# A change to a kernel

A Trainium2 kernel in Tile. Each change is traced through the code before it is run; then its result is given, and at the end why.

## The inputs

From the reference program:

~~~python
D_MODEL = 2048
BATCH = 1
SEQ = 256
DEPTH = 1
HEAD_DIM = 128
N_HEADS_DIFF = 6
N_HEADS_MOBA = 4
N_HEADS_DIL = 6
N_SELF_HEADS = N_HEADS_DIFF + N_HEADS_MOBA + N_HEADS_DIL
W_DIFF = N_HEADS_DIFF * HEAD_DIM
W_MOBA = N_HEADS_MOBA * HEAD_DIM
W_DIL = N_HEADS_DIL * HEAD_DIM
MIX_WIDTH = W_DIFF + W_MOBA + W_DIL
DIFF_QK_DIM = HEAD_DIM // 2
Q_BLOCK = 128
MOBA_BLOCK = 256
MOBA_TOPK = 3
MOBA_Q_CHUNK = 64
DIL_PAIRS = ((128, 1), (512, 4), (2048, 16))
DIL_BLOCK = 128
N_BUCKETS = 32
REL_MAX_DIST = 2048
N_MEM = 256
N_MEM_HEADS = 4
MEM_WIDTH = N_MEM_HEADS * HEAD_DIM
D_FF = 5632
CONV_WIDTH = 3
NORM_EPS = 1e-6
NEG_INF = -1e30
kernel_name = 'hybrid_diff_moba_dilated_trunk'
_drawn_inputs = setup_inputs
def setup_inputs(seed: int = 0) -> dict:
    key = jax.random.key(seed)
    ks = jax.random.split(key, 19)
    f32 = jnp.float32
    def w(k, shape, fan_in):
        return jax.random.normal(k, shape, f32) * fan_in ** -0.5
    def gain(k, shape):
        return 1.0 + 0.02 * jax.random.normal(k, shape, f32)
    return {
        'x': jax.random.normal(ks[0], (BATCH, SEQ, D_MODEL), f32),
        'mem': jax.random.normal(ks[1], (BATCH, N_MEM, D_MODEL), f32),
        'w_in': w(ks[2], (DEPTH, D_MODEL, 3 * MIX_WIDTH), D_MODEL),
        'w_out': w(ks[3], (DEPTH, MIX_WIDTH, D_MODEL), MIX_WIDTH),
        'g_mix': gain(ks[4], (DEPTH, D_MODEL)),
        'diff_lambda': 0.1 * jax.random.normal(ks[5], (DEPTH, 4, DIFF_QK_DIM), f32),
        'diff_subln': gain(ks[6], (DEPTH, HEAD_DIM)),
        'rel_bias_table': 0.3 * jax.random.normal(ks[7], (N_BUCKETS, N_SELF_HEADS), f32),
        'g_cross': gain(ks[8], (DEPTH, D_MODEL)),
        'g_mem': gain(ks[9], (DEPTH, D_MODEL)),
        'w_cq': w(ks[10], (DEPTH, D_MODEL, MEM_WIDTH), D_MODEL),
        'w_ckv': w(ks[11], (DEPTH, D_MODEL, 2 * MEM_WIDTH), D_MODEL),
        'w_co': w(ks[12], (DEPTH, MEM_WIDTH, D_MODEL), MEM_WIDTH),
        'g_ffn': gain(ks[13], (DEPTH, D_MODEL)),
        'w_up': w(ks[14], (DEPTH, D_MODEL, 2 * D_FF), D_MODEL),
        'conv_w': w(ks[15], (DEPTH, CONV_WIDTH, D_FF), CONV_WIDTH),
        'conv_b': 0.01 * jax.random.normal(ks[16], (DEPTH, D_FF), f32),
        'w_down': w(ks[17], (DEPTH, D_FF, D_MODEL), D_FF),
        'g_final': gain(ks[18], (D_MODEL,)),
    }
def setup_inputs(seed=0):
    import zlib
    import numpy as np
    out = dict(_drawn_inputs(seed))
    spreads = {}
    factors = {'g_mix': 3.32,
     'diff_subln': 5.417,
     'g_cross': 8.0,
     'g_mem': 8.0,
     'g_ffn': 4.043,
     'conv_b': 28.277,
     'g_final': 8.083}
    for name, (base, spread) in spreads.items():
        noise = np.random.default_rng([zlib.crc32(name.encode()), seed]).standard_normal(out[name].shape)
        drawn = base * np.exp(spread * noise) if base else spread * noise
        out[name] = __import__('jax').numpy.asarray(drawn.astype(out[name].dtype))
    for name, factor in factors.items():
        out[name] = (out[name] * factor).astype(out[name].dtype)
    return out
~~~

## The kernel

This version passes the check below.

~~~python
import math
from contextlib import ExitStack
import numpy as np
import concourse.bass as bass
import concourse.tile as tile
from concourse import mybir
from concourse.masks import make_identity
from concourse._compat import with_exitstack
F32 = mybir.dt.float32
F32R = mybir.dt.float32r
AF = mybir.ActivationFunctionType
ALU = mybir.AluOpType
AX = mybir.AxisListType
P = 128
D = 2048
S = 256
NT = 2
KD = D // P
HA, HB, HC = 6, 4, 6
NH = HA + HB + HC
DFF = 5632
KF = DFF // P
CW = 3
NMH = 4
MW = NMH * P
NBUCK = 32
EPS = 1e-6
NEG = -1.0e30
LAM_INIT = 0.8 - 0.6 * math.exp(-0.3 * 0)
HALF = 1024
NRAW = 4
NSPLIT = 5
LEAD = 4
NACC = 5
MIX, MEM, CROSS, FFN = range(4)
BUCKET_AT = list(range(17)) + [22, 30, 40, 54, 73, 99, 134, 182, 246]
RL = 384
def bias_constants():
    dist = 255 - np.arange(RL)
    bucket = np.searchsorted(np.array(BUCKET_AT), np.maximum(dist, 0), side="right") - 1
    onehot = np.zeros((NBUCK, RL), np.float32)
    onehot[bucket, np.arange(RL)] = dist >= 0
    add = np.full((NH, RL), NEG, np.float32)
    add[: HA + HB, dist >= 0] = 0.0
    times = (dist <= 128).astype(int) + (dist % 4 == 0) + (dist % 16 == 0)
    seen = (dist >= 0) & (times > 0)
    add[HA + HB :, seen] = np.log(times[seen].astype(np.float64)).astype(np.float32)
    return onehot, add
@with_exitstack
def trunk(ctx, tc, x, mem, gains, w_in, w_out, diff_lambda, rel_bias_table, w_cq, w_ckv, w_co, w_up, conv, w_down,
          g_final, onehot, biasadd, out):
    nc = tc.nc
    PE, DVE, ACT, POOL, SP = nc.tensor, nc.vector, nc.scalar, nc.gpsimd, nc.sync
    PSUM = bass.MemoryType.PSUM
    cst = ctx.enter_context(tc.tile_pool(name="cst", bufs=1))
    wpool = ctx.enter_context(tc.tile_pool(name="wpool", bufs=1))
    tmp = ctx.enter_context(tc.tile_pool(name="tmp", bufs=1))
    buf0 = ctx.enter_context(tc.tile_pool(name="buf0", bufs=1))
    psum = ctx.enter_context(tc.tile_pool(name="psum", bufs=1, space=PSUM))
    dram = ctx.enter_context(tc.tile_pool(name="dram", bufs=1, space=bass.MemoryType.DRAM))
    att_ctx = ExitStack()
    buf1 = att_ctx.enter_context(tc.tile_pool(name="buf1", bufs=1))
    head_ctx = ExitStack()
    pools = {"att": head_ctx.enter_context(tc.tile_pool(name="heads", bufs=1))}
    ctx.enter_context(tc.manual_schedule())
    def acc_tile():
        return psum.tile([P, 512], F32, tag="acc", name="acc", bufs=NACC)
    def at_tile():
        return psum.tile([P, 512], F32, tag="at", name="at", bufs=8 - NACC)
    turn = [0]
    def any_tile():
        turn[0] += 1
        return (acc_tile if turn[0] % 8 < NACC else at_tile)()
    def small(n, name, bufs=4):
        return tmp.tile([P, n], F32, tag=f"sm_{name}", name=name, bufs=bufs)
    class Piece:
        def __init__(self, srcs, mm, extra=None):
            self.srcs, self.mm, self.extra = srcs, mm, extra
            self.raw = None
            self.parts = [None, None]
    pieces = []
    def wsrc(w, row0, nk, col0, ncol):
        pitch = w.shape[-1]
        return bass.AP(tensor=w.tensor, offset=w.offset + row0 * pitch + col0,
                       ap=[[pitch, P], [P * pitch, nk], [1, ncol]])
    def new_raw(p):
        if p.raw is None:
            p.raw = wpool.tile([P, 2 * HALF], F32, tag="raw", name="raw", bufs=NRAW)
    def load(p):
        new_raw(p)
        at = 0
        for src in p.srcs:
            n = 1
            for _, c in src.ap[1:]:
                n *= c
            dst = p.raw[:, at:at + n]
            if len(src.ap) == 3:
                dst = dst.rearrange("p (k n) -> p k n", k=src.ap[1][1])
            SP.dma_start(dst, src)
            at += n
        assert at == 2 * HALF
    def load_half(p, h):
        new_raw(p)
        src = p.srcs[0]
        k = src.ap[1][1] // 2
        half = bass.AP(tensor=src.tensor, offset=src.offset + h * k * src.ap[1][0],
                       ap=[list(src.ap[0]), [src.ap[1][0], k], list(src.ap[2])])
        SP.dma_start(p.raw[:, h * HALF:(h + 1) * HALF].rearrange("p (k n) -> p k n", k=k), half)
    def split_hi(p, h):
        hi = wpool.tile([P, HALF], F32R, tag="hi", name="hi", bufs=NSPLIT)
        lo = wpool.tile([P, HALF], F32R, tag="lo", name="lo", bufs=NSPLIT)
        ACT.copy(hi, p.raw[:, h * HALF:(h + 1) * HALF])
        p.parts[h] = (hi, lo)
        if p.extra is not None and h == 0:
            p.extra[0]()
    def split_lo(p, h):
        hi, lo = p.parts[h]
        DVE.tensor_tensor(lo, p.raw[:, h * HALF:(h + 1) * HALF], hi.bitcast(F32), op=ALU.subtract)
        if p.extra is not None and h == 0:
            p.extra[1]()
    pre, post = {}, {}
    def before(i, f):
        pre.setdefault(i, []).append(f)
    def after(i, f):
        post.setdefault(i, []).append(f)
    def now():
        return 2 * len(pieces)
    cur = [0]
    gT = cst.tile([P, 4 * KD + 1], F32, name="gT")
    ACT.dma_start(gT, gains)
    subg = gT[:, 4 * KD:]
    mhalf = cst.tile([P, 1], F32, name="mhalf")
    POOL.memset(mhalf, -0.5)
    ones = cst.tile([P, 1], F32, name="ones")
    POOL.memset(ones, 1.0)
    ident = cst.tile([P, P], F32, name="ident")
    make_identity(nc, ident)
    ACT.copy(small(1, "first", 1), mhalf)
    xT = cst.tile([P, KD, S], F32, name="xT")
    def rstd_of(ss, n, width, r=None):
        ms = small(width, f"ms{width}")
        DVE.tensor_scalar(ms, ss, 1.0 / n, EPS, op0=ALU.mult, op1=ALU.add)
        if r is None:
            r = small(width, f"rstd{width}")
        POOL.tensor_tensor(r, ms, mhalf.to_broadcast([P, width]) if width > 1 else mhalf, op=ALU.pow)
        return r
    def high(src, g, dst, k):
        ACT.activation(dst()[:, k, :S], src, AF.Copy, scale=gT[:, g * KD + k:g * KD + k + 1])
    def low(src, g, dst, k):
        DVE.scalar_tensor_tensor(dst()[:, k, S:], src, gT[:, g * KD + k:g * KD + k + 1], dst()[:, k, :S].bitcast(F32),
                                 op0=ALU.mult, op1=ALU.subtract)
    def put(i, src, g, dst, k):
        for j in range(2):
            after(i, lambda j=j: high(src(k + j), g, dst, k + j))
            before(i + 1, lambda j=j: low(src(k + j), g, dst, k + j))
    def xblock(k):
        return xT[:, k, :]
    rcol, rrow = {}, {}
    squares = {}
    def square_part(i, key, c, src):
        st = {}
        def square():
            tag, bufs = ("v", 2) if key == "x" else ("sq", 1) if c else ("sqsum", 2)
            st["t"] = t = pools["att"].tile([P, NT, 512], F32, tag=tag, name="sq", bufs=bufs).rearrange("p t n -> p (t n)")
            if not c:
                squares[key] = t
            ACT.activation(t, src(), AF.Square)
        after(i, square)
        if c:
            before(i + 1, lambda: DVE.tensor_tensor(squares[key], squares[key], st["t"], op=ALU.add))
    def norm_factors(i, key):
        st = {}
        def fold():
            q = squares[key]
            for n in (2 * S, S):
                DVE.tensor_tensor(q[:, :n], q[:, :n], q[:, n:2 * n], op=ALU.add)
        def total():
            st["s"] = at_tile()
            for t in range(NT):
                PE.matmul(st["s"][:, t:t + 1], squares[key][:, t * P:(t + 1) * P], ones, start=True, stop=True)
        def column():
            rcol[key] = tmp.tile([P, 2], F32, name=f"rcol_{key}")
            rstd_of(st["s"][:, :2], D, 2, rcol[key])
        def turn():
            st["p"] = at_tile()
            for t in range(NT):
                PE.matmul(st["p"][:, t * P:(t + 1) * P], rcol[key][:, t:t + 1].to_broadcast([P, P]), ident,
                          start=True, stop=True)
        def row():
            rrow[key] = tmp.tile([P, S], F32, tag="rrow", name="rrow", bufs=2)
            ACT.copy(rrow[key], st["p"][:, :S])
        before(i, fold)
        after(i, total)
        before(i + 1, column)
        after(i + 2, turn)
        after(i + 3, row)
    def square_sum(src, acc, n=512):
        junk = tmp.tile([P, 512], mybir.dt.bfloat16, tag="junk", name="junk", bufs=1)
        ACT.activation(junk[:, :n], src, AF.Square, accum_out=acc)
    def sources(w, ks, col0, ncol):
        srcs, at = [], 0
        while at < len(ks):
            n = 1
            while at + n < len(ks) and ks[at + n] == ks[at] + n:
                n += 1
            srcs.append(wsrc(w, ks[at] * P, n, col0, ncol))
            at += n
        return srcs
    def wstat_chunk(w, col0, src, evac, korder=tuple(range(KD)), bank=acc_tile, wide=True):
        accs = [None] * 4
        last = len(korder) // 4 - 1
        def mm(pi):
            def f(p, h):
                hi, lo = (a.rearrange("p (k n) -> p k n", k=2) for a in p.parts[h])
                if pi == 0 and h == 0:
                    accs[:] = [bank() for _ in range(4)]
                def high(n, j):
                    i = 4 * pi + 2 * h + j
                    w, x = hi[:, j, n * P:(n + 1) * P], src()[:, korder[i], :]
                    if wide:
                        PE.matmul(accs[n], w, x, start=(i == 0), stop=False)
                    else:
                        PE.matmul(accs[n][:, :S], w, x[:, :S], start=(i == 0), stop=False)
                        PE.matmul(accs[n][:, :S], w, x[:, S:], start=False, stop=False)
                def low(n, j):
                    i = 4 * pi + 2 * h + j
                    PE.matmul(accs[n][:, :S], lo[:, j, n * P:(n + 1) * P], src()[:, korder[i], :S], start=False,
                              stop=(i == len(korder) - 1))
                if cur[0] <= 2:
                    for f in (high, low):
                        for j in range(2):
                            for n in range(4):
                                f(n, j)
                    return
                for n in range(4):
                    for j in range(2):
                        high(n, j)
                        low(n, j)
                    if pi == last and h == 1:
                        evac(n, accs[n])
            return f
        for pi in range(last + 1):
            pieces.append(Piece(sources(w, korder[4 * pi:4 * pi + 4], col0, 512), mm(pi)))
    def astat_chunk(w, col0, ncol, src, evac, korder):
        accs = [None] * NT
        nk = 2 * HALF // ncol
        nkh = nk // 2
        last = len(korder) // nk - 1
        def mm(pi):
            def f(p, h):
                hi, lo = (a.rearrange("p (k n) -> p k n", k=nkh) for a in p.parts[h])
                for t in range(NT):
                    if pi == 0 and h == 0:
                        accs[t] = acc_tile()
                    o = accs[t][:, :ncol]
                    for j in range(nkh):
                        i = nk * pi + nkh * h + j
                        k = korder[i]
                        xh = src()[:, k, t * P:(t + 1) * P]
                        xl = src()[:, k, S + t * P:S + (t + 1) * P]
                        PE.matmul(o, xh, hi[:, j, :], start=(i == 0), stop=False)
                        PE.matmul(o, xh, lo[:, j, :], start=False, stop=False)
                        PE.matmul(o, xl, hi[:, j, :], start=False, stop=(i == len(korder) - 1))
                    if pi == last and h == 1:
                        evac(t, o)
            return f
        for pi in range(last + 1):
            pieces.append(Piece(sources(w, korder[pi * nk:(pi + 1) * nk], col0, ncol), mm(pi)))
    def merge(a):
        t = tmp.tile([P, S], F32, tag="mg", name="mg", bufs=4)
        ACT.copy(t, a[:, S:])
        DVE.tensor_tensor(t, a[:, :S], t, op=ALU.add)
        return t
    def turned(a):
        return a.rearrange("p (t n) -> p t n", t=2)[:, :, ::-1]
    def merge_to(n, place, a, scale, key, wait=0, order=lambda a: a):
        m = merge(a)
        before(cur[0] + 1 + wait + n // 2,
               lambda: DVE.scalar_tensor_tensor(place(), order(m), scale, order(rrow[key]), op0=ALU.mult,
                                                op1=ALU.mult))
    def high_low(hi, lo, x, scale=1.0):
        ACT.activation(hi, x, AF.Copy, scale=scale)
        DVE.scalar_tensor_tensor(lo, x, scale, hi.bitcast(F32), op0=ALU.mult, op1=ALU.subtract)
    qT, kT, vN = {}, {}, {}
    hT = {}
    mixed = {}
    cross = {}
    lam = small(1, "lam", 1)
    bias_dram = dram.tile([NH, RL], F32, name="bias_dram")
    BT = {}
    def load_bias(h):
        BT[h] = pools["att"].tile([P, S], F32, tag="bias", name="bias", bufs=4)
        src = bass.AP(tensor=bias_dram.tensor, offset=bias_dram.offset + h * RL, ap=[[1, P], [1, S]])
        SP.dma_start(BT[h], src)
    def store_high(h, dst, o, scale=1.0):
        ACT.activation(dst[:, h, :S], o, AF.Copy, scale=scale)
    def store_low(h, dst, o, scale=1.0):
        DVE.scalar_tensor_tensor(dst[:, h, S:], o, scale, dst[:, h, :S].bitcast(F32), op0=ALU.mult,
                                 op1=ALU.subtract)
    SEG = (slice(0, P), slice(P, 3 * P))
    def products(out, a, b, first=True, last=True):
        for i, (u, w) in enumerate(((0, 0), (0, 1), (1, 0))):
            PE.matmul(out, a[u], b[w], start=first and i == 0, stop=last and i == 2)
    def spare(n):
        return mixed["t"][:, HA + 2 * (n % 2):HA + 2 * (n % 2) + 2, :]
    def parts_high(n, h):
        for j, x in enumerate((qT[h], kT[h])):
            o = P * (1 - j)
            ACT.copy(spare(n)[:, j, o:S], x[:, o:])
    def parts_low(n, h):
        for j, x in enumerate((qT[h], kT[h])):
            o = P * (1 - j)
            DVE.tensor_tensor(spare(n)[:, j, S + o:], x[:, o:], spare(n)[:, j, o:S].bitcast(F32),
                              op=ALU.subtract)
    def scores(n, h, lo=0, hi=P):
        sp = at_tile()
        PE.matmul(sp[:, SEG[0]], qT[h][lo:hi, :P], kT[h][lo:hi, :P], start=True, stop=True)
        w = spare(n)[lo:hi]
        products(sp[:, SEG[1]], [w[:, 0, u * S + P:(u + 1) * S] for u in range(2)],
                 [w[:, 1, u * S:(u + 1) * S] for u in range(2)])
        return sp
    def biased(sp, b, nm):
        s = pools["att"].tile([P, RL], F32, tag="s", name="s", bufs=3)
        m = small(2, "m")
        for t, bt in enumerate((b[:, P:], b)):
            DVE.tensor_tensor_reduce(out=s[:, SEG[t]], in0=sp[:, SEG[t]], in1=bt, scale=1.0, scalar=-3.0e38,
                                     op0=ALU.add, op1=ALU.max, accum_out=m[:, t:t + 1])
        DVE.tensor_scalar_mul(nm, m, -1.0)
        return s
    def exps(s, nm, l):
        for t in range(2):
            ACT.activation(s[:, SEG[t]], s[:, SEG[t]], AF.Exp, bias=nm[:, t:t + 1], accum_out=l[:, t:t + 1])
    def transposed(s):
        pt = at_tile()
        for j in range(3):
            PE.transpose(pt[:, j * P:(j + 1) * P], s[:, j * P:(j + 1) * P], ident)
        return pt
    def copied(pt):
        t = pools["att"].tile([P, RL], F32, tag="pt", name="pt", bufs=4)
        ACT.copy(t.rearrange("p (j n) -> p j n", j=3), pt[:, :3 * P].rearrange("p (j n) -> p j n", j=3)[:, :, ::-1])
        return t
    def set_in(st, key, f):
        st[key] = f()
    def plain_head(i, n, h, v, vcol, ipv=0):
        st = {}
        def softmax():
            st["nm"], st["l"] = small(2, "nm"), small(2, "l2")
            st["s"] = biased(st["sp"], BT[h], st["nm"])
        def normal():
            r = small(2, "r2")
            DVE.reciprocal(r, st["l"])
            for t in range(2):
                DVE.tensor_scalar_mul(st["s"][:, SEG[t]], st["s"][:, SEG[t]], r[:, t:t + 1])
        def pv():
            pt, vv = st["pt"], vN[v]
            st["o"] = o = at_tile()
            c = slice(vcol * P, (vcol + 1) * P)
            PE.matmul(o[:, :S], vv[:, 0, c], pt[:, :S], start=True, stop=False)
            PE.matmul(o[:, P:S], vv[:, 1, c], pt[:, S:3 * P], start=False, stop=True)
        after(i - 1, lambda: parts_high(n, h))
        before(i, lambda: parts_low(n, h))
        after(i, lambda: set_in(st, "sp", lambda: scores(n, h)))
        before(i + 1, softmax)
        after(i + 1, lambda: exps(st["s"], st["nm"], st["l"]))
        before(i + 2, normal)
        after(i + 3, lambda: set_in(st, "tp", lambda: transposed(st["s"])))
        after(i + 4, lambda: set_in(st, "pt", lambda: copied(st["tp"])))
        j = max(i + 5, ipv)
        after(j, pv)
        after(j + 1, lambda: store_high(h, mixed["t"], st["o"][:, :S]))
        before(j + 2, lambda: store_low(h, mixed["t"], st["o"][:, :S]))
    def diff_head(i, n, h, v, vcol):
        st = {}
        def score():
            st["sp"] = [scores(n, h, 64 * c, 64 * c + 64) for c in range(2)]
        def softmax():
            st["nm"], st["l"] = small(4, "nm4"), small(4, "l4")
            st["s"] = [biased(st["sp"][c], BT[h], st["nm"][:, 2 * c:2 * c + 2]) for c in range(2)]
        def exp():
            for c in range(2):
                exps(st["s"][c], st["nm"][:, 2 * c:2 * c + 2], st["l"][:, 2 * c:2 * c + 2])
        def normal():
            r, rl = small(4, "r4"), small(2, "rl")
            DVE.reciprocal(r, st["l"])
            DVE.tensor_scalar_mul(rl, r[:, 2:], lam)
            s0, s1 = st["s"]
            for t in range(2):
                DVE.tensor_scalar_mul(s1[:, SEG[t]], s1[:, SEG[t]], rl[:, t:t + 1])
            for t in range(2):
                DVE.scalar_tensor_tensor(s0[:, SEG[t]], s0[:, SEG[t]], r[:, t:t + 1], s1[:, SEG[t]],
                                         op0=ALU.mult, op1=ALU.subtract)
        def pv():
            pt, vv = st["pt"], vN[v]
            st["o"] = o = at_tile()
            c = slice(vcol * P, (vcol + 1) * P)
            PE.matmul(o[:, :P], pt[:, :P], vv[:, 0, c], start=True, stop=True)
            PE.matmul(o[:, P:S], pt[:, P:S], vv[:, 0, c], start=True, stop=False)
            PE.matmul(o[:, P:S], pt[:, S:3 * P], vv[:, 1, c], start=False, stop=True)
        def square():
            st["ss"] = small(2, "ss2")
            for t in range(2):
                square_sum(st["o"][:, t * P:(t + 1) * P], st["ss"][:, t:t + 1], P)
        def factor():
            st["r"] = rstd_of(st["ss"], P, 2)
        def subnorm():
            st["on"] = pools["att"].tile([P, S], F32, tag="on", name="on", bufs=2)
            for t in range(2):
                DVE.tensor_scalar_mul(st["on"][:, t * P:(t + 1) * P], st["o"][:, t * P:(t + 1) * P],
                                      st["r"][:, t:t + 1])
        def turn():
            st["ot"] = at_tile()
            for t in range(2):
                PE.transpose(st["ot"][:, t * P:(t + 1) * P], st["on"][:, t * P:(t + 1) * P], ident)
        after(i - 1, lambda: parts_high(n, h))
        before(i, lambda: parts_low(n, h))
        after(i, score)
        before(i + 1, softmax)
        after(i + 1, exp)
        before(i + 2, normal)
        after(i + 3, lambda: set_in(st, "tp", lambda: transposed(st["s"][0])))
        after(i + 4, lambda: set_in(st, "pt", lambda: copied(st["tp"])))
        after(i + 5, pv)
        after(i + 6, square)
        before(i + 7, factor)
        before(i + 8, subnorm)
        after(i + 9, turn)
        after(i + 10, lambda: store_high(h, mixed["t"], st["ot"][:, :S], subg))
        before(i + 11, lambda: store_low(h, mixed["t"], st["ot"][:, :S], subg))
    def cross_head(i, h, ipv):
        st = {}
        def score():
            st["sp"] = sp = (acc_tile if h % 2 else at_tile)()
            q, k = qT["x", h], kT["x", h]
            for t in range(2):
                products(sp[:, t * S:(t + 1) * S], [q[:, u, t * P:(t + 1) * P] for u in range(2)],
                         [k[:, u, :] for u in range(2)])
        def maxima():
            m, st["nm"] = small(2, "m"), small(2, "nm")
            DVE.tensor_reduce(m, st["sp"].rearrange("p (t n) -> p t n", t=2), axis=AX.X, op=ALU.max)
            DVE.tensor_scalar_mul(st["nm"], m, -1.0)
        def exp():
            st["s"] = pools["att"].tile([P, 512], F32, tag="s", name="s", bufs=3)
            st["l"] = small(2, "l2")
            for t in range(2):
                sl = slice(t * S, (t + 1) * S)
                ACT.activation(st["s"][:, sl], st["sp"][:, sl], AF.Exp, bias=st["nm"][:, t:t + 1],
                               accum_out=st["l"][:, t:t + 1])
        def normal():
            r = small(2, "r2")
            DVE.reciprocal(r, st["l"])
            for t in range(2):
                sl = slice(t * S, (t + 1) * S)
                DVE.tensor_scalar_mul(st["s"][:, sl], st["s"][:, sl], r[:, t:t + 1])
        def turn():
            st["tp"] = (acc_tile if h % 2 else at_tile)()
            for t in range(2):
                for kb in range(2):
                    PE.transpose(st["tp"][:, (2 * kb + t) * P:(2 * kb + t + 1) * P],
                                 st["s"][:, (2 * t + kb) * P:(2 * t + kb + 1) * P], ident)
        pt = [lambda u=u: cross["t"][:, NMH + 2 * h + u, :] for u in range(2)]
        def low():
            DVE.tensor_tensor(pt[1](), st["tp"], pt[0]().bitcast(F32), op=ALU.subtract)
        def pv():
            vv = [cross["t"][:, 3 * NMH + 2 * u:3 * NMH + 2 * u + 2, h * P:(h + 1) * P] for u in range(2)]
            st["o"] = o = at_tile()
            for kb in range(2):
                products(o[:, :S], [x[:, kb, :] for x in vv], [x()[:, kb * S:(kb + 1) * S] for x in pt],
                         kb == 0, kb == 1)
            high_low(cross["t"][:, h, :S], cross["t"][:, h, S:], o[:, :S])
        after(i, score)
        before(i + 1, maxima)
        after(i + 1, exp)
        before(i + 2, normal)
        after(i + 2, turn)
        after(i + 3, lambda: ACT.copy(pt[0](), st["tp"]))
        before(i + 4, low)
        after(ipv, pv)
    def group(col0, nheads, h0, tag, qscale):
        def put(dst, h, scale):
            def f(n, a):
                dst[h] = t = pools["att"].tile([P, S], F32, tag="qk", name="qk", bufs=16)
                late = 6 if cur[0] < KD // 2 else 0
                if dst is qT:
                    merge_to(n, lambda: t.rearrange("p (t n) -> p t n", t=2), a, scale, "x", late, turned)
                else:
                    merge_to(n, lambda: t, a, scale, "x", late)
            return f
        puts = [put(qT, h0 + i, qscale) for i in range(nheads)] + [put(kT, h0 + i, 1.0) for i in range(nheads)]
        for c in range(2 * nheads // 4):
            wstat_chunk(w_in, col0 + c * 512, lambda: hT["h"], lambda n, a, c=c: puts[4 * c + n](n, a))
        vcol = col0 + 2 * nheads * P
        done = 0
        while done < nheads * P:
            ncol = min(512, nheads * P - done)
            key = (tag, done // 512)
            def evac(t, o, key=key, ncol=ncol):
                if t == 0:
                    vN[key] = pools["att"].tile([P, NT, 512], F32, tag="v", name="v", bufs=2)
                ACT.activation(vN[key][:, t, :ncol], o, AF.Copy, scale=rcol["x"][:, t:t + 1])
            astat_chunk(w_in, vcol + done, ncol, lambda: hT["h"], evac, list(range(KD)))
            done += ncol
    A0, B0, C0 = 0, 3 * HA * P, 3 * (HA + HB) * P
    group(A0, HA, 0, "A", 64 ** -0.5)
    startA = now()
    group(C0, HC, HA + HB, "C", P ** -0.5)
    startC = now()
    group(B0, HB, HA, "B", P ** -0.5)
    startB = now() - 8
    order = []
    for h in range(HA):
        i = startA + (0, 6, 11, 17, 22, 28)[h]
        order.append((i, h))
        diff_head(i, h, h, ("A", h // 4), h % 4)
    for j in range(HC):
        order.append((startC + 3 * j, HA + HB + j))
        plain_head(startC + 3 * j, HA + j, HA + HB + j, ("C", j // 4), j % 4)
    for j in range(HB):
        i = startB + (1, 3, 4, 6)[j]
        order.append((i, HA + j))
        plain_head(i, HA + HC + j, HA + j, ("B", 0), j, startB + 8)
    for i, h in order:
        after(i - 6, lambda h=h: load_bias(h))
    def add_out(c, wide=True):
        def evac(n, a):
            xk = xT[:, 4 * c + n, :]
            if wide:
                DVE.tensor_tensor(xk, a[:, S:], xk, op=ALU.add)
            DVE.tensor_tensor(xk, a[:, :S], xk, op=ALU.add)
        return evac
    def xpart(c):
        return xT[:, 4 * c:4 * c + 4, :].rearrange("p k n -> p (k n)")
    korder = list(range(HA)) + list(range(HA + HB, NH)) + list(range(HA, HA + HB))
    wstat_chunk(w_out, 0, lambda: mixed["t"], add_out(0), korder)
    memdone = now()
    for c in range(1, 4):
        wstat_chunk(w_out, c * 512, lambda: mixed["t"], add_out(c), korder)
    memx = {}
    def load_mem(i):
        memx[i] = pools["att"].tile([P, 4, S], F32, tag="mem", name="memx", bufs=1)
        SP.dma_start(memx[i], mem[:, 4 * i:4 * i + 4, :])
    def new_mem():
        hT["mem"] = buf0.tile([P, KD, 2 * S], F32R, tag="hT", name="hT")
    def open_cross():
        head_ctx.close()
        pools.update(att=att_ctx.enter_context(tc.tile_pool(name="cross", bufs=1)))
    after(memdone - 1, open_cross)
    after(memdone - 1, lambda: load_mem(0))
    before(memdone, new_mem)
    for i in range(4):
        at = memdone + 2 + 6 * i
        for c in range(2):
            put(at + c, lambda k, i=i: memx[i][:, k - 4 * i, :], MEM, lambda: hT["mem"], 4 * i + 2 * c)
        square_part(at + 1, "mem", i, lambda i=i: memx[i].rearrange("p k n -> p (k n)"))
        if i:
            after(at - 3, lambda i=i: load_mem(i))
    startX = now()
    norm_factors(memdone + 23, "mem")
    for c in range(4):
        square_part(memdone + 8 * c, "x1", c, lambda c=c: xpart(c))
    norm_factors(startX + 2, "x1")
    wstat_chunk(w_ckv, 0, lambda: hT["mem"], lambda n, a: put_qk(kT, n, a, 1.0, "mem"))
    def put_qk(dst, n, a, scale, key):
        m = merge(a)
        i = cur[0] + 1 + n // 2
        dst["x", n] = w = pools["att"].tile([P, 2, S], F32R, tag="qk", name="qk", bufs=2 * NMH)
        before(i, lambda: DVE.scalar_tensor_tensor(m, m, scale, rrow[key], op0=ALU.mult, op1=ALU.mult))
        after(i, lambda: ACT.copy(w[:, 0, :], m))
        before(i + 1, lambda: DVE.tensor_tensor(w[:, 1, :], m, w[:, 0, :].bitcast(F32), op=ALU.subtract))
    def new_h1():
        hT["h1"] = buf1.tile([P, KD, 2 * S], F32R, tag="hT", name="hT")
    before(startX, new_h1)
    for i in range(8):
        put(startX + i, xblock, CROSS, lambda: hT["h1"], 2 * i)
    wstat_chunk(w_cq, 0, lambda: hT["h1"], lambda n, a: put_qk(qT, n, a, P ** -0.5, "x1"))
    startV = now()
    def new_cross():
        cross["t"] = buf1.tile([P, KD, 2 * S], F32R, tag="hT", name="hT")
    def evac_v(u):
        def f(t, o):
            hi, lo = (cross["t"][:, 3 * NMH + 2 * w + t, u * S:(u + 1) * S] for w in range(2))
            high_low(hi, lo, o, rcol["mem"][:, t:t + 1])
        return f
    before(startV + 1, new_cross)
    for u in range(2):
        astat_chunk(w_ckv, MW + u * S, S, lambda: hT["mem"], evac_v(u), list(range(KD)))
    for h in range(NMH):
        cross_head(startV + (1, 1, 2, 2)[h], h, startV + (5, 6, 7, 7)[h])
    startO = now()
    for c in range(4):
        wstat_chunk(w_co, c * 512, lambda: cross["t"], add_out(c, False), list(range(NMH)), wide=False)
    startF = now()
    ffn = {}
    def new_h2():
        hT["h2"] = buf0.tile([P, KD, 2 * S], F32R, tag="hT", name="hT")
    before(startO + 1, new_h2)
    for c in range(8):
        put(startO + 2 + c, xblock, FFN, lambda: hT["h2"], 2 * c)
    for c in range(4):
        square_part(startO + 2 * c + 3, "x2", c, lambda c=c: xpart(c))
    def open_ffn():
        att_ctx.close()
        f = ctx.enter_context(tc.tile_pool(name="ffn", bufs=1))
        ffn["p"] = f
        ffn["a"] = f.tile([P, KF, S], F32, name="a")
    after(startF + 6, open_ffn)
    norm_factors(startF + 3, "x2")
    gate = {}
    def evac_g(c, n, a):
        m = merge(a)
        k = 4 * c + n
        def conv():
            DVE.tensor_tensor(m, m, rrow["x2"], op=ALU.mult)
            gate[k] = y = ffn["p"].tile([P, S], F32, tag="y", name="y", bufs=6)
            DVE.tensor_scalar(y, m, convT[:, k, CW - 1:CW], convT[:, k, CW:CW + 1], op0=ALU.mult, op1=ALU.add)
            for j in range(1, CW):
                DVE.scalar_tensor_tensor(y[:, j:], m[:, :S - j], convT[:, k, CW - 1 - j:CW - j], y[:, j:],
                                         op0=ALU.mult, op1=ALU.add)
        before(cur[0] + 1 + n, conv)
        after(cur[0] + 1 + n, lambda: ACT.activation(gate[k], gate[k], AF.Silu))
    def evac_u(c, n, a):
        m = merge(a)
        k = 4 * c + n
        def gated():
            DVE.tensor_tensor(m, m, rrow["x2"], op=ALU.mult)
            DVE.tensor_tensor(ffn["a"][:, k, :], m, gate.pop(k), op=ALU.mult)
        before(cur[0] + 1 + n, gated)
    for c in range(DFF // 512):
        wstat_chunk(w_up, c * 512, lambda: hT["h2"], lambda n, a, c=c: evac_g(c, n, a),
                    bank=any_tile)
        wstat_chunk(w_up, DFF + c * 512, lambda: hT["h2"], lambda n, a, c=c: evac_u(c, n, a),
                    bank=any_tile)
    def turn_back(i, c):
        st = []
        def turn():
            for t in range(NT):
                st.append(any_tile())
                for j in range(4):
                    PE.transpose(st[t][:, j * P:(j + 1) * P], xT[:, 4 * c + j, t * P:(t + 1) * P], ident)
        def back():
            for t in range(NT):
                ACT.copy(xtok(t, c), st[t])
        after(i, turn)
        after(i + 1, back)
    def xtok(t, c):
        return xT[:, 4 * c + 2 * t:4 * c + 2 * t + 2, :].rearrange("p k n -> p (k n)")
    for c in range(4):
        turn_back(startF + 20 + 8 * c, c)
    outs = {}
    parts = {}
    TAIL = 2
    def a_high(k):
        f = ffn["p"]
        hi = f.tile([P, S], F32R, tag="ah", name="ah", bufs=4)
        lo = f.tile([P, S], F32R, tag="al", name="al", bufs=4)
        ACT.copy(hi, ffn["a"][:, k, :])
        parts[k] = hi, lo
    def a_low(k):
        hi, lo = parts[k]
        DVE.tensor_tensor(lo, ffn["a"][:, k, :], hi.bitcast(F32), op=ALU.subtract)
    def down_mm(p, k, h, t, n):
        hi, lo = p.parts[h]
        ah, al = (a[:, t * P:(t + 1) * P] for a in parts[k])
        o = outs[t, 2 * h + n]
        wh, wl = hi[:, n * 512:(n + 1) * 512], lo[:, n * 512:(n + 1) * 512]
        PE.matmul(o, ah, wh, start=(k == 0), stop=False)
        PE.matmul(o, ah, wl, start=False, stop=False)
        PE.matmul(o, al, wh, start=False, stop=(k == KF - 1))
    ss3 = small(8, "ss3", 1)
    fin = {}
    def finish(n, t, og, r):
        col = slice(n * 512, (n + 1) * 512)
        if t and n % 2:
            DVE.scalar_tensor_tensor(og[:, col], xtok(t, n), r, gfin["t"][:, col], op0=ALU.mult, op1=ALU.mult)
        elif t or n < 2:
            ACT.activation(og[:, col], og[:, col], AF.Copy, scale=r)
        else:
            (DVE, POOL)[n - 2].tensor_scalar_mul(og[:, col], og[:, col], r)
        SP.dma_start(out[t * P:(t + 1) * P, col], og[:, col])
    def down(k):
        def f(p, h):
            if k == 0 and h == 0:
                for t in range(NT):
                    for n in range(4):
                        outs[t, n] = any_tile()
            fin[k] = p
            if k < KF - TAIL:
                for t in range(NT):
                    for n in range(2):
                        down_mm(p, k, h, t, n)
            elif k == KF - 1 and h == 1:
                done = None
                for t in range(NT):
                    og = wpool.tile([P, 2 * HALF], F32, tag="raw", name="raw", bufs=NRAW)
                    ms = small(2, "msf")
                    ss = ss3[:, 4 * t:4 * t + 4]
                    for n in range(4):
                        for kk in range(KF - TAIL, KF):
                            down_mm(fin[kk], kk, n // 2, t, n % 2)
                        col = slice(n * 512, (n + 1) * 512)
                        xc = xtok(t, n)
                        DVE.tensor_tensor(xc, outs[t, n], xc, op=ALU.add)
                        square_sum(xc, ss[:, n:n + 1])
                        if done:
                            for m in ((3, 0, 1), (2,), (), ())[n]:
                                finish(m, *done)
                        gains = ((), (0,), (), (2,)) if t else ((0,), (1,), (2,), (3,))
                        for m in gains[n]:
                            col = slice(m * 512, (m + 1) * 512)
                            DVE.tensor_tensor(og[:, col], xtok(t, m), gfin["t"][:, col], op=ALU.mult)
                    DVE.reduce_sum(ms[:, 0:1], ss[:, :3], axis=AX.X)
                    DVE.tensor_scalar(ms[:, 0:1], ms[:, 0:1], 1.0 / D, EPS, op0=ALU.mult, op1=ALU.add)
                    DVE.scalar_tensor_tensor(ms[:, 1:2], ss[:, 3:4], 1.0 / D, ms[:, 0:1], op0=ALU.mult, op1=ALU.add)
                    r = small(1, "rfin")
                    POOL.tensor_tensor(r, ms[:, 1:2], mhalf, op=ALU.pow)
                    done = t, og, r
                for n in range(4):
                    finish(n, *done)
        return f
    for k in range(KF):
        src = bass.AP(tensor=w_down.tensor, offset=w_down.offset + k * P * D, ap=[[D, P], [1, D]])
        pieces.append(Piece([src], down(k), (lambda k=k: a_high(k), lambda k=k: a_low(k))))
    gfin = {}
    def load_final():
        gfin["t"] = ffn["p"].tile([P, D], F32, name="gfin")
        SP.dma_start(gfin["t"], bass.AP(tensor=g_final.tensor, offset=g_final.offset, ap=[[0, P], [1, D]]))
    after(startF + 10, load_final)
    def load_x(a, n):
        SP.dma_start(xT[:, a:a + n, :], x[:, a:a + n, :])
    def load_block(p, k):
        new_raw(p)
        src = p.srcs[0]
        SP.dma_start(p.raw[:, k * 512:(k + 1) * 512],
                     bass.AP(tensor=src.tensor, offset=src.offset + k * src.ap[1][0],
                             ap=[list(src.ap[0]), list(src.ap[2])]))
    load_x(0, 2)
    load_block(pieces[0], 0)
    load_block(pieces[0], 1)
    load_x(2, 2)
    load_half(pieces[0], 1)
    load_x(4, 4)
    load_half(pieces[1], 0)
    load_half(pieces[1], 1)
    load_x(8, 4)
    load_half(pieces[2], 0)
    load_half(pieces[2], 1)
    load_x(12, 4)
    warm = acc_tile()
    for _ in range(24):
        PE.transpose(warm[:, :P], ident, ident)
    hT["h"] = buf0.tile([P, KD, 2 * S], F32R, tag="hT", name="hT")
    def put_x(k):
        for f in (high, low):
            for j in range(2):
                f(xblock(k + j), MIX, lambda: hT["h"], k + j)
    def split(i):
        split_hi(pieces[i // 2], i % 2)
        split_lo(pieces[i // 2], i % 2)
    put_x(0)
    p = pieces[0]
    p.parts[0] = hi, lo = [wpool.tile([P, HALF], F32R, tag=t, name=t, bufs=NSPLIT) for t in ("hi", "lo")]
    for j in range(2):
        c = slice(j * 512, (j + 1) * 512)
        ACT.copy(hi[:, c], p.raw[:, c])
        DVE.tensor_tensor(lo[:, c], p.raw[:, c], hi[:, c].bitcast(F32), op=ALU.subtract)
    put_x(2)
    split(1)
    load(pieces[3])
    nload = 4
    for i in range(6):
        after(i, lambda i=i: (put_x(2 * i + 4), split(i + 2)))
    for c in range(4):
        square_part(c + 5, "x", c, lambda c=c: xpart(c))
    norm_factors(10, "x")
    mixed["t"] = buf1.tile([P, KD, 2 * S], F32R, tag="hT", name="hT")
    table = cst.tile([NBUCK, NH], F32, name="table")
    convT = cst.tile([P, KF, CW + 1], F32, name="convT")
    oh = pools["att"].tile([P, RL], F32, tag="s", name="s", bufs=3)[:NBUCK]
    badd = pools["att"].tile([P, RL], F32, tag="s", name="s", bufs=3)[:NH]
    lp = pools["att"].tile([P, S], F32, tag="on", name="on", bufs=2).rearrange("p (a b) -> p a b", a=4)
    def load_small():
        SP.dma_start(table, rel_bias_table)
        SP.dma_start(oh, onehot)
        SP.dma_start(badd, biasadd)
        SP.dma_start(lp, bass.AP(tensor=diff_lambda.tensor, offset=diff_lambda.offset, ap=[[0, P], [64, 4], [1, 64]]))
        SP.dma_start(convT, conv)
    after(6, load_small)
    def setup_small():
        DVE.tensor_scalar_mul(subg, subg, 1.0 - LAM_INIT)
        e = small(2, "lamsum", 1)
        for i in range(2):
            j = tmp.tile([P, 64], F32, tag="lj", name="lj", bufs=1)
            DVE.tensor_tensor_reduce(out=j, in0=lp[:, 2 * i, :], in1=lp[:, 2 * i + 1, :], scale=1.0, scalar=0.0,
                                     op0=ALU.mult, op1=ALU.add, accum_out=e[:, i:i + 1])
        ACT.activation(e, e, AF.Exp)
        DVE.tensor_tensor(lam, e[:, 0:1], e[:, 1:2], op=ALU.subtract)
        DVE.tensor_scalar_add(lam, lam, LAM_INIT)
        pr = at_tile()
        PE.matmul(pr[:NH, :RL], table, oh, start=True, stop=True)
        rev = pools["att"].tile([P, RL], F32, tag="s", name="s", bufs=3)[:NH]
        DVE.tensor_tensor(rev, pr[:NH, :RL], badd, op=ALU.add)
        POOL.dma_start(bias_dram, rev)
    after(15, setup_small)
    nsplit = 8
    for i in range(2 * len(pieces)):
        cur[0] = i
        new = []
        while nsplit < min(2 * len(pieces), i + 1 + LEAD if i > 2 else 0):
            while nload < len(pieces) and nload <= nsplit // 2 + NRAW - 2:
                load(pieces[nload])
                nload += 1
            new.append((pieces[nsplit // 2], nsplit % 2))
            nsplit += 1
        for p, h in new:
            split_hi(p, h)
        for f in pre.pop(i, []):
            f()
        for p, h in new:
            split_lo(p, h)
        pieces[i // 2].mm(pieces[i // 2], i % 2)
        for f in post.pop(i, []):
            f()
    assert not pre and not post, (sorted(pre), sorted(post))
def packed(a):
    return a.reshape(-1, P, a.shape[-1]).transpose(1, 0, 2)
def kernel(**inputs):
    import concourse.bacc as bacc
    from concourse.bass_utils import run_bass_kernel_spmd
    v = {name: np.asarray(a) for name, a in inputs.items()}
    gains = np.concatenate([packed(v[n][0][:, None])[:, :, 0] for n in ("g_mix", "g_mem", "g_cross", "g_ffn")]
                           + [v["diff_subln"][0][:, None]], axis=1)
    conv = packed(np.concatenate([v["conv_w"][0], v["conv_b"]], axis=0).T)
    onehot, add = bias_constants()
    arrays = {"x": packed(v["x"][0].T), "mem": packed(v["mem"][0].T), "gains": gains, "w_in": v["w_in"][0],
              "w_out": v["w_out"][0], "diff_lambda": v["diff_lambda"][0], "rel_bias_table": v["rel_bias_table"],
              "w_cq": v["w_cq"][0], "w_ckv": v["w_ckv"][0], "w_co": v["w_co"][0], "w_up": v["w_up"][0],
              "conv": conv, "w_down": v["w_down"][0], "g_final": v["g_final"], "onehot": onehot, "biasadd": add}
    arrays = {f"in_{name}": np.ascontiguousarray(a) for name, a in arrays.items()}
    nc = bacc.Bacc("TRN2", target_bir_lowering=False, num_devices=1)
    args = [nc.dram_tensor(name, a.shape, mybir.dt.from_np(a.dtype), kind="ExternalInput").ap()
            for name, a in arrays.items()]
    args.append(nc.dram_tensor("out_0", (S, D), F32, kind="ExternalOutput").ap())
    with tile.TileContext(nc) as tc:
        trunk(tc, *args)
    r = run_bass_kernel_spmd(nc, [arrays], core_ids=[0])
    return np.asarray(r.results[0]["out_0"]).reshape(1, S, D)
~~~

## The check

Each version is built for the chip and then run in the instruction-level simulator with its race detector on. The run must end, and the outputs must be finite and agree with the reference within bounds. A version can fail by a data race, a semaphore race, a deadlock, NaN or inf, wrong values, a read of memory that it has not written, or a refusal by the build. The simulator fills memory that was never written with NaN and refuses most reads of bytes that still belong to an earlier tile. Tile gives a tile its slot at its first write; tiles of one tag take their slots in the order in which the code first writes them, while other ready work may be reordered; a deadlock over slots is found when the kernel is built.

## Change 1, to the kernel above

~~~diff
--- before.py
+++ after.py
@@ -312,13 +312,23 @@
             o = P * (1 - j)
             DVE.tensor_tensor(spare(n)[:, j, S + o:], x[:, o:], spare(n)[:, j, o:S].bitcast(F32),
                               op=ALU.subtract)
-    def scores(n, h, lo=0, hi=P):
-        sp = at_tile()
-        PE.matmul(sp[:, SEG[0]], qT[h][lo:hi, :P], kT[h][lo:hi, :P], start=True, stop=True)
-        w = spare(n)[lo:hi]
-        products(sp[:, SEG[1]], [w[:, 0, u * S + P:(u + 1) * S] for u in range(2)],
-                 [w[:, 1, u * S:(u + 1) * S] for u in range(2)])
-        return sp
+    def scores(n, h, rows):
+        sps = [at_tile() for _ in rows]
+        for sp, r in zip(sps, rows):
+            PE.matmul(sp[:, SEG[0]], qT[h][r, :P], kT[h][r, :P], start=True, stop=True)
+        def rest():
+            for i, (u, v) in enumerate(((0, 0), (0, 1), (1, 0))):
+                for sp, r in zip(sps, rows):
+                    w = spare(n)[r]
+                    PE.matmul(sp[:, SEG[1]], w[:, 0, u * S + P:(u + 1) * S], w[:, 1, v * S:(v + 1) * S],
+                              start=(i == 0), stop=(i == 2))
+        last.append(rest)
+        return sps
+    last = []
+    def rest_of_scores():
+        for f in last:
+            f()
+        last.clear()
     def biased(sp, b, nm):
         s = pools["att"].tile([P, RL], F32, tag="s", name="s", bufs=3)
         m = small(2, "m")
@@ -341,7 +351,7 @@
         return t
     def set_in(st, key, f):
         st[key] = f()
-    def plain_head(i, n, h, v, vcol, ipv=0):
+    def plain_head(i, itr, ipv, n, h, v, vcol):
         st = {}
         def softmax():
             st["nm"], st["l"] = small(2, "nm"), small(2, "l2")
@@ -359,20 +369,20 @@
             PE.matmul(o[:, P:S], vv[:, 1, c], pt[:, S:3 * P], start=False, stop=True)
         after(i - 1, lambda: parts_high(n, h))
         before(i, lambda: parts_low(n, h))
-        after(i, lambda: set_in(st, "sp", lambda: scores(n, h)))
+        after(i, lambda: set_in(st, "sp", lambda: scores(n, h, [slice(0, P)])[0]))
         before(i + 1, softmax)
         after(i + 1, lambda: exps(st["s"], st["nm"], st["l"]))
         before(i + 2, normal)
-        after(i + 3, lambda: set_in(st, "tp", lambda: transposed(st["s"])))
-        after(i + 4, lambda: set_in(st, "pt", lambda: copied(st["tp"])))
-        j = max(i + 5, ipv)
+        after(itr, lambda: set_in(st, "tp", lambda: transposed(st["s"])))
+        after(itr + 1, lambda: set_in(st, "pt", lambda: copied(st["tp"])))
+        j = ipv
         after(j, pv)
         after(j + 1, lambda: store_high(h, mixed["t"], st["o"][:, :S]))
         before(j + 2, lambda: store_low(h, mixed["t"], st["o"][:, :S]))
     def diff_head(i, n, h, v, vcol):
         st = {}
         def score():
-            st["sp"] = [scores(n, h, 64 * c, 64 * c + 64) for c in range(2)]
+            st["sp"] = scores(n, h, [slice(0, 64), slice(64, P)])
         def softmax():
             st["nm"], st["l"] = small(4, "nm4"), small(4, "l4")
             st["s"] = [biased(st["sp"][c], BT[h], st["nm"][:, 2 * c:2 * c + 2]) for c in range(2)]
@@ -419,10 +429,10 @@
         before(i + 2, normal)
         after(i + 3, lambda: set_in(st, "tp", lambda: transposed(st["s"][0])))
         after(i + 4, lambda: set_in(st, "pt", lambda: copied(st["tp"])))
-        after(i + 5, pv)
-        after(i + 6, square)
-        before(i + 7, factor)
-        before(i + 8, subnorm)
+        after(i + 6, pv)
+        after(i + 7, square)
+        before(i + 8, factor)
+        before(i + 9, subnorm)
         after(i + 9, turn)
         after(i + 10, lambda: store_high(h, mixed["t"], st["ot"][:, :S], subg))
         before(i + 11, lambda: store_low(h, mixed["t"], st["ot"][:, :S], subg))
@@ -508,16 +518,19 @@
     startB = now() - 8
     order = []
     for h in range(HA):
-        i = startA + (0, 6, 11, 17, 22, 28)[h]
+        i = startA + 6 * h
         order.append((i, h))
         diff_head(i, h, h, ("A", h // 4), h % 4)
     for j in range(HC):
-        order.append((startC + 3 * j, HA + HB + j))
-        plain_head(startC + 3 * j, HA + j, HA + HB + j, ("C", j // 4), j % 4)
-    for j in range(HB):
-        i = startB + (1, 3, 4, 6)[j]
+        i = startC + 3 * j
+        order.append((i, HA + HB + j))
+        plain_head(i, i + 3, i + 6, HA + j, HA + HB + j, ("C", j // 4), j % 4)
+    for j, at in enumerate(((2, 5, 8), (2, 5, 9), (6, 8, 12), (6, 9, 12))):
+        i, itr, ipv = (startB + a for a in at)
         order.append((i, HA + j))
-        plain_head(i, HA + HC + j, HA + j, ("B", 0), j, startB + 8)
+        plain_head(i, itr, ipv, HA + HC + j, HA + j, ("B", 0), j)
+    for i in range(startA, startB + 9):
+        after(i, rest_of_scores)
     for i, h in order:
         after(i - 6, lambda h=h: load_bias(h))
     def add_out(c, wide=True):
~~~

### Trace

**Step 1. The hunks in order.**
- `scores` now takes a list of row slices. It allocates every `at` bank first and writes SEG[0] of each. SEG[1] is deferred to a closure put in `last`.
- `rest_of_scores` drains `last`. It is registered with `after` for steps startA to startB+8.
- `plain_head` takes explicit `itr` and `ipv`, which move the transposes, `pv` and the stores.
- `diff_head` moves `pv` from i+5 to i+6, `square` to i+7, `factor` to i+8 and `subnorm` to i+9.
- The A heads start at startA+6h instead of offsets (0, 6, 11, 17, 22, 28). The C heads keep i but `pv` moves to i+6. The B heads start at +2, +2, +6, +6 with new `itr` and `ipv`.
- Tags touched by timing include `at` (3 banks), `v` (2 slots), `qk` (16), `bias`, and the spare parts in `mixed["t"][:, 6:10]`.

**Step 2. Step numbers.** Group A has 3 wstat chunks of 4 pieces, one V chunk of 512 columns (nk=4, 4 pieces) and one of 256 columns (nk=8, 2 pieces). That is 18 pieces, so startA = 36. Group C has the same shape, so startC = 72. Group B has 8+4 = 12 pieces, which ends at 96, so startB = 88.

**Step 3. Deferred score products.** Could a softmax read SEG[1] before `rest` writes it? Scores run at post 36, 42, ..., 66, then 72, 75, ..., 87, then 90 and 94, all inside 36..96. `rest_of_scores` is registered after all heads, so it comes last in each post list, before the softmax at pre i+1. The trunk-level `last` is a list. The integers named `last` in `wstat_chunk` and `astat_chunk` and the parameter in `products` are local, so no name is confused.

**Step 4. PSUM flags and row tiles.** The diff head uses rows 0-63 for one bank and 64-127 for the other. Each bank is written from one row tile only, so the interleaving puts no two row tiles in one bank. In each bank the SEG[0] group has stopped before SEG[1] starts with `start=True`. By the Trainium skill's PSUM page, that start clears bits and not data, so SEG[0] keeps its values. Operands and widths (128x128, then 128x256) match the old ones.

**Step 5. Spare parts.** `spare(n)` is k 6-7 for even n and 8-9 for odd n. C5 (n=11) reads at 87. B0 and B1 (n=12, 13) write at post 89 and read at 90. B2 and B3 (n=14, 15) write at post 93 and read at 94. The first B output store is at post 97, after the last read. B2 and B3 finish with `store_low` at pre 102, and `w_out` takes k 6, 7 at 102 and 8, 9 at 103. Every order here holds.

**Step 6. `at` banks for A.** At post i+6 the tiles are o(h) plus two score banks of the next head: 3. At post i+9, o is released by `subnorm` at pre i+9, then ot(h) and tp(h+1) are taken: 2. Three slots suffice.

**Step 7. `at` banks at post 90.** C4 (i=84) takes o, C5 (i=87) takes tp, and B0 and B1 each take a score bank: 4 tiles for 3 slots. Does the fourth block for ever? tp(C5) is released by `copied` on ACT at post 91. Before it ACT has `split_hi` of half 95, whose slot comes from mm(90), and `store_high` of C4, which needs `pv` from post 90. Both PE producers precede the blocked matmul, so ACT can reach `copied` and free a bank. This is a stall on the printed order, not a cycle.

**Step 8. `qk` slots.** The 12 A tiles plus C's first 4 at 43 fill 16. At 51, four are needed, and heads 0, 1, 2 (scores at 36, 42, 48) have freed six. At 59, four are needed: two left plus two from head 3 at 54. It is exactly enough.

**Step 9. `v` slots.** `vN` has `tag="v", bufs=2`. ("A",0) serves heads 0-3 and ("A",1) serves heads 4-5. C's V chunks occupy halves 60..67 and 68..71.
- ("C",0) is first written in mm(67). Head 3 has i = 54 and its `pv` is at post 60, so ("A",0) is free by then.
- ("C",1) is first written in mm(71), through `ACT.activation(vN[key][:, t, :ncol], o, ...)`. Head 5 now has i = 36+30 = 66, and `after(i + 6, pv)` places its read of ("A",1) at post 72. Before the change it was 36+28+5 = 69.

So at 71 the two slots hold ("C",0), whose first `pv` is at 78, and ("A",1), still to be read at 72. The ACT evacuation has to wait for head 5's `pv` on PE.

**Step 10. Can PE reach that `pv`?** `ctx.enter_context(tc.manual_schedule())` keeps the written order. Between them on PE stands mm(72), the first half of a B wstat chunk, which takes four `acc` banks from NACC = 5. The V chunk of 68..71 still holds two, since its readers are the blocked evacuations. Three are free: n = 0, 1, 2 get banks. The matmul for n = 3 needs the bank of `accs[0]`, which is released by the blocked ACT copy.

The cycle is: ACT evac(71) waits for the release of ("A",1) by `pv` at post 72. That `pv` sits behind mm(72) n=3 on PE. That matmul waits for the `acc` bank that evac(71) reads.

Could another slot open it? ("C",0) has readers at 78 and later, behind the same PE work. The x-square users of tag `v` ended around step 10. Nothing opens it.

**Step 11. Remaining `v` use.** ("B",0) is written at 95. The readers of ("C",0) end at 72+9+6 = 87, so that slot is free.

**Step 12. Weighing.** The deferred products, the spare parts and the `qk` count all close. The four `at` tiles at 90 only stall. The `v` slot cycle at steps 71 and 72 depends on no timing, only on the written order and the counts 2 and 5, and it comes earlier than step 90. The forecast is a slot deadlock, expected to be found when the kernel is built. The remaining doubt is whether the builder could move the ready `pv` ahead of mm(72).

Verdict before the run: it deadlocks (chance of passing: 5 in 100).

### Result

The version deadlocked.

~~~text
DeadlockException: Deadlock detected!
Tile v_2286 (needed by I-2287, InstActivation from kernel.py::509) is waiting for a slot of tag 'v' (without tag= or offset=, a tile's tag is its name) of pool 'heads' (bufs=2); all of that tag's slots are held by v_1065, v_2134.
Tile acc_2314 (needed by I-2327, InstMatmult from kernel.py::221) is waiting for a slot of tag 'acc' (without tag= or offset=, a tile's tag is its name) of pool 'psum' (bufs=5); all of that tag's slots are held by acc_2170, acc_2183, acc_2311, acc_2312, acc_2313.
Tile raw_2447 (needed by I-2448, InstDMACopy from kernel.py::99) is waiting for a slot of tag 'raw' (without tag= or offset=, a tile's tag is its name) of pool 'wpool' (bufs=4); all of that tag's slots are held by raw_2152, raw_2236, raw_2303, raw_2376.
If the tiles on a line above must be live at the same time, raise bufs= for their tag or give some of them another tag.
  line 855, in kernel: with tile.TileContext(nc) as tc:
~~~

## Trying a fix

Steps 9 and 10 found this fault: v_2286 is ("C",1), with v_1065 as ("A",1) and v_2134 as ("C",0) holding the slots. acc_2314 is the n = 3 bank of mm(72), while acc_2170 and acc_2183 await evacuation. raw_2447 is likely only queued behind the cycle.

~~~diff
--- before.py
+++ after.py
@@ -519,5 +519,5 @@
     order = []
     for h in range(HA):
-        i = startA + 6 * h
+        i = startA + 6 * h - h // 5
         order.append((i, h))
         diff_head(i, h, h, ("A", h // 4), h % 4)
~~~

Head 5 starts at 65, so its `pv` falls at post 71, before mm(72) on PE. Its transposed weights are copied at post 69, ahead of the blocked evacuation on ACT. The `at` tiles stay within three: two scores at 65, o(4) at 66, ot(4) at 69. The `qk`, `bias` and spare orders still hold. The remaining risk is the four-tile stall at post 90, which ACT can open; a pass is likely. Chance of passing: 87 in 100.

The patched version passed the check.

The patched version passed in the simulator and was not run on a chip, which bears out the cycle and shows that any stall at post 90 opens. The patch cures the fault for the check: the evacuation in mm(71) still waits for head 5's `pv`, which PE can now reach. It gives up one step of spacing, five between heads 4 and 5 instead of six. The code shows no second place to mend.

## Why change 1 failed

A tile gets its slot only after the last use of the slot's earlier tile. With two `v` slots, the writer of a third tile may therefore wait for a reader on another engine, provided that the reader does not stand behind work which needs what the writer, or work queued behind the writer, must produce or release. Before the change, head 5's read at post 69 stood ahead of mm(72) on PE, which protected these lines.

On a chip. The build stops while the instructions are being ordered, so no program exists and nothing reaches a chip.

The trace in hindsight. The forecast of the trace was right, and steps 9 and 10 decided it. The doubt in step 12, whether the builder moves `pv` ahead of mm(72), is settled by the first run: it did not.

Step 3 is false in "it comes last in each post list": `after(i - 6, lambda h=h: load_bias(h))` is registered later, and several of those steps lie in 36..96. The needed fact, that the rest runs after the scores and before the softmax, still holds.

The first run did not settle step 7. The patched version keeps its four `at` tiles at post 90 and passes, so they close no cycle, as that step argued.

To carry over. When a change delays the last use of a tile, find the step that first writes the tile which must take over its slot. Where that write comes earlier in the written order, check that no work ahead of the delayed use on its engine waits for a result or a slot that the blocked writer, or work queued behind it, must give.
